# A change to a kernel

A Trainium2 kernel in Tile for eight cores. Each change is traced through the code before it is run; then its result is given, and at the end why.

## The inputs

From the reference program:

~~~python
D_MODEL = 2048
BATCH = 1
SEQ = 256
DEPTH = 1
N_MIXERS = 2
EPS = 1e-6
ML_HEADS = 8
ML_DQK = 128
ML_DV = 256
ML_CHUNK = 64
GATE_CAP = 15.0
SW_HEADS = 32
SW_KV_HEADS = 4
SW_HEAD_DIM = 64
SW_WINDOW = 128
SW_BLOCK = 128
D_FF = 5632
CONV_WIDTH = 3
kernel_name = "hybrid_mlstm_swa_convffn_adaln"
_drawn_inputs = setup_float32
def setup_float32(seed: int = 0) -> dict:
    key = jax.random.key(0)
    ks = jax.random.split(key, 24)
    D, F = D_MODEL, D_FF
    H = ML_HEADS
    ml_in = 2 * H * ML_DQK + 2 * H * ML_DV + 2 * H
    sw_in = (SW_HEADS + 2 * SW_KV_HEADS) * SW_HEAD_DIM
    def nrm(k, shape, scale):
        return jax.random.normal(k, shape, jnp.float32) * scale
    f_bias = jnp.linspace(3.0, 6.0, H, dtype=jnp.float32)
    gate_bias = jnp.concatenate([nrm(ks[4], (H,), 0.1), f_bias + nrm(ks[5], (H,), 0.1)])
    return {
        "x": nrm(ks[0], (BATCH, SEQ, D), 1.0),
        "c": nrm(ks[1], (BATCH, D), 1.0),
        "l0_w_mod": nrm(ks[2], (D, 6 * D), 0.5 * D ** -0.5),
        "l0_b_mod": nrm(ks[3], (6 * D,), 0.01),
        "l0_w_in": nrm(ks[6], (D, ml_in), D ** -0.5),
        "l0_gate_bias": gate_bias,
        "l0_h_norm": 1.0 + nrm(ks[7], (H * ML_DV,), 0.02),
        "l0_w_out": nrm(ks[8], (H * ML_DV, D), (H * ML_DV) ** -0.5),
        "l0_w_up": nrm(ks[9], (D, 2 * F), D ** -0.5),
        "l0_conv_w": nrm(ks[10], (CONV_WIDTH, 2 * F), CONV_WIDTH ** -0.5),
        "l0_conv_b": nrm(ks[11], (2 * F,), 0.01),
        "l0_w_down": nrm(ks[12], (F, D), F ** -0.5),
        "l1_w_mod": nrm(ks[13], (D, 6 * D), 0.5 * D ** -0.5),
        "l1_b_mod": nrm(ks[14], (6 * D,), 0.01),
        "l1_w_qkv": nrm(ks[15], (D, sw_in), D ** -0.5),
        "l1_q_norm": 1.0 + nrm(ks[16], (SW_HEAD_DIM,), 0.02),
        "l1_k_norm": 1.0 + nrm(ks[17], (SW_HEAD_DIM,), 0.02),
        "l1_sinks": nrm(ks[18], (SW_HEADS,), 1.0),
        "l1_w_out": nrm(ks[19], (SW_HEADS * SW_HEAD_DIM, D), (SW_HEADS * SW_HEAD_DIM) ** -0.5),
        "l1_w_up": nrm(ks[20], (D, 2 * F), D ** -0.5),
        "l1_conv_w": nrm(ks[21], (CONV_WIDTH, 2 * F), CONV_WIDTH ** -0.5),
        "l1_conv_b": nrm(ks[22], (2 * F,), 0.01),
        "l1_w_down": nrm(ks[23], (F, D), F ** -0.5),
    }
def setup_float32(seed=0):
    import zlib
    import numpy as np
    out = dict(_drawn_inputs(seed))
    spreads = {}
    factors = {'l0_b_mod': 4.938, 'l0_h_norm': 78.974, 'l0_conv_b': 87.613}
    for name, (base, spread) in spreads.items():
        noise = np.random.default_rng([zlib.crc32(name.encode()), seed]).standard_normal(out[name].shape)
        drawn = base * np.exp(spread * noise) if base else spread * noise
        out[name] = __import__('jax').numpy.asarray(drawn.astype(out[name].dtype))
    for name, factor in factors.items():
        out[name] = (out[name] * factor).astype(out[name].dtype)
    return out
def setup_inputs():
    return {k: jnp.asarray(v).astype(jnp.bfloat16) for k, v in setup_float32(0).items()}
~~~

## The kernel

This version passes the check below.

~~~python
import concourse.bass as bass
import concourse.tile as tile
from concourse import mybir
from concourse.masks import make_identity
BF = mybir.dt.bfloat16
F32 = mybir.dt.float32
ACT = mybir.ActivationFunctionType
ALU = mybir.AluOpType
D = 2048
S = 256
NH = 8
DK = 128
DV = 256
FF = 5632
FC = FF // 8
KT = D // 128
EPS = 1e-6
CAP = 15.0
GROUPS = [list(range(8))]
def input_shard_spec():
    return {}
def kernel(tc, ins, outs):
    nc = tc.nc
    with nc.allow_non_contiguous_dma(reason="per-core column slices"), nc.allow_low_precision(
        reason="bf16 operands"
    ):
        _body(tc, nc, ins, outs[0])
def _body(tc, nc, ins, out):
    x_d = ins["x"]
    w_mod = ins["l0_w_mod"]
    w_in = ins["l0_w_in"]
    w_out = ins["l0_w_out"]
    w_up = ins["l0_w_up"]
    w_down = ins["l0_w_down"]
    pe, act, dve, pool, sp = nc.tensor, nc.scalar, nc.vector, nc.gpsimd, nc.sync
    ET = mybir.EngineType
    with (
        tc.sbuf_pool(name="per", bufs=1) as per,
        tc.sbuf_pool(name="wk", bufs=2) as wk,
        tc.sbuf_pool(name="wmp", bufs=3) as wmp,
        tc.psum_pool(name="pm", bufs=5) as pm,
        tc.psum_pool(name="pt", bufs=3) as pt,
        tc.manual_schedule(engines={ET.PE, ET.Activation, ET.DVE, ET.Pool, ET.SP}),
    ):
        def P(shape, dt, name):
            return per.tile(shape, dt, name=name)
        ev0 = P([128, 8, 4], F32, "ev0")
        ev1 = [P([128, 8, 2, 128], BF, f"ev1_{h}") for h in range(2)]
        UC = [128, 129]
        NU = [2 * c + 2 for c in UC]
        ev2 = [P([128, 8, NU[h]], BF, f"ev2_{h}") for h in range(2)]
        ev3 = [[P([128, 8, 128], BF, f"ev3_{t}{h}") for h in range(2)] for t in range(2)]
        ev4 = [[P([128, 8, 128], BF, f"ev4_{t}{h}") for h in range(2)] for t in range(2)]
        shared = [ev0, *ev1, *ev2, *ev3[0], *ev3[1], *ev4[0], *ev4[1]]
        history = []
        def load(dst, src, depth=4):
            i = sp.dma_start(out=dst, in_=src)
            if len(history) >= depth:
                tc.add_manual_dep(i.ins, history[-depth], mybir.DependencyInfo(
                    mybir.DependencyClass.Sync, mybir.DependencyReason.DATA), reason="bounded load queue")
            history.append(i.ins.name)
        c16 = P([16, 128], BF, "c16")
        sp.dma_start(out=c16[:], in_=ins["c"][0, :].rearrange("(k p) -> k p", p=128))
        xr = per.tile([128, 2, D], BF, name="xr", tag="big8")
        def load_x(t):
            for h in range(2):
                load(xr[:, t, h * 1024:(h + 1) * 1024], x_d[0, t * 128:(t + 1) * 128, h * 1024:(h + 1) * 1024])
        load_x(0)
        load_x(1)
        pid = nc.partition_id(engines=[ET.SP, ET.Pool, ET.DVE])
        act.preload_act_table_set("natural_log_exp_and_others")
        wmod_v = w_mod.rearrange("(k p) (s n) -> p k s n", p=128, s=6)
        def load_mod(seg):
            w = wmp.tile([128, KT, 256], BF, name=f"wm{seg}", tag="wm")
            for k in range(0, KT, 4):
                load(w[:, k:k + 4, :], wmod_v[:, k:k + 4, seg, bass.ds(pid * 256, 256)])
            return w
        wsc1 = load_mod(1)
        wsh1 = load_mod(0)
        idb = P([128, 128], BF, "idb")
        make_identity(nc, idb[:])
        st = P([14, 128], BF, "st")
        pool.dma_start(out=st[0:12, :], in_=ins["l0_b_mod"].rearrange("(s n) -> s n", s=6)[:, bass.ds(pid * 256, 256)]
                       .rearrange("s (j p) -> s j p", p=128))
        pool.dma_start(out=st[12:14, :], in_=ins["l0_h_norm"][bass.ds(pid * 256, 256)].rearrange("(j p) -> j p", p=128))
        gb = P([128, 2], BF, "gb")
        pool.dma_start(out=gb[:], in_=ins["l0_gate_bias"].rearrange("(a h) -> a h", h=8)[:, bass.ds(pid, 1)]
                       .rearrange("a h -> (a h)").partition_broadcast(128))
        epst = P([128, 1], F32, "epst")
        dve.memset(epst[:], EPS)
        idf = P([128, 128], F32, "idf")
        make_identity(nc, idf[:])
        maskT = P([128, 128], BF, "maskT")
        dve.memset(maskT[:], 0.0)
        pool.affine_select(out=maskT[:], in_=maskT[:], compare_op=ALU.is_ge, fill=-30000.0,
                           base=0, pattern=[[1, 128]], channel_multiplier=-1)
        tri = P([128, 128], F32, "tri")
        dve.memset(tri[:], 1.0)
        pool.affine_select(out=tri[:], in_=tri[:], compare_op=ALU.is_ge, fill=0.0,
                           base=0, pattern=[[1, 128]], channel_multiplier=-1)
        zer = P([128, 512], BF, "zer")
        dve.memset(zer[:], 0.0)
        win_v = w_in.rearrange("(k p) n -> p k n", p=128)
        NV = 272
        win = per.tile([128, KT * 784], BF, name="win", tag="win")
        wvg = win[:, 0:KT * NV].rearrange("p (k n) -> p k n", k=KT)
        wqk = win[:, KT * NV:KT * (NV + 256)].rearrange("p (k a n) -> p k a n", k=KT, a=2)
        wo = win[:, KT * (NV + 256):KT * 784].rearrange("p (k n) -> p k n", k=KT)
        load(wvg[:, :, 256:272], win_v[:, :, 6144:6160])
        for k in range(0, KT, 4):
            load(wvg[:, k:k + 4, 0:256], win_v[:, k:k + 4, bass.ds(2048 + pid * 256, 256)])
        win_qk = win_v[:, :, 0:2048].rearrange("p k (a n) -> p k a n", a=2)
        for k in range(0, KT, 4):
            for a in range(2):
                load(wqk[:, k:k + 4, a, :], win_qk[:, k:k + 4, a, bass.ds(pid * 128, 128)])
        for k in range(0, KT, 4):
            load(wo[:, k:k + 4, :], win_v[:, k:k + 4, bass.ds(4096 + pid * 256, 256)])
        xs = P([128, 2, 256], BF, "xs")
        load(xs[:], x_d[0].rearrange("(t p) d -> p t d", p=128)[:, :, bass.ds(pid * 256, 256)])
        wout = P([128, KT, 256], BF, "wout")
        wout_v = w_out.rearrange("(k p) n -> p k n", p=128)
        for k in range(0, KT, 4):
            load(wout[:, k:k + 4, :], wout_v[:, k:k + 4, bass.ds(pid * 256, 256)])
        wmg1 = load_mod(2)
        wsc2 = load_mod(4)
        wsh2 = load_mod(3)
        wu = P([128, KT, 2, FC], BF, "wu")
        wup_v = w_up.rearrange("(k p) (a n) -> p k a n", p=128, a=2)
        for k in range(0, KT):
            load(wu[:, k, :, 0:256], wup_v[:, k, :, bass.ds(pid * FC, 256)], 6)
        for a in range(2):
            for k in range(0, KT, 2):
                load(wu[:, k:k + 2, a, 256:FC], wup_v[:, k:k + 2, a, bass.ds(pid * FC + 256, FC - 256)])
        wd = per.tile([128, 6, D], BF, name="wd", tag="win")
        for k in range(6):
            lo = 64 if k == 5 else 0
            for h in range(1 if lo else 2):
                w = D if lo else D // 2
                load(wd[lo:128, k, h * w:(h + 1) * w],
                     w_down[bass.ds(pid * FC + k * 128, 128 - lo), h * w:(h + 1) * w])
        wmg2 = load_mod(5)
        v1 = P([128, 2, 257], BF, "v1")
        aT = [P([128, 6, 128], BF, f"aT{t}") for t in range(2)]
        onesb = P([128, 1], BF, "onesb")
        onesf = P([128, 128], F32, "onesf")
        negf = P([1, 128], F32, "negf")
        with tc.collective(replica_groups=GROUPS, shared_outs=[b[:] for b in shared], sems=13) as cc:
            sems = list(cc.sems)
            def exchange(dst, src, pattern, rearrange=False):
                sem = sems.pop(0)
                kw = dict(rearrange=pattern) if rearrange else dict(repeat=pattern)
                cc.remote_dma_broadcast_einops(dst, src, remote_sem=sem, **kw)
                cc.wait_inc(sem, 16, acquire=[dst])
            pc = pt.tile([128, 16], BF, name="pc", tag="t")
            pe.transpose(pc[:], c16[:], idb[0:16, 0:16])
            ce = wk.tile([128, 16], F32, name="ce")
            act.activation(ce[:], pc[:], ACT.Exp, scale=-1.0)
            dve.tensor_scalar(ce[:], ce[:], 1.0, None, ALU.add)
            dve.reciprocal(ce[:], ce[:])
            sc = P([128, 16], BF, "sc")
            dve.tensor_tensor(sc[:], ce[:], pc[:], ALU.mult)
            dve.memset(onesf[:], 1.0)
            dve.memset(onesb[:], 1.0)
            dve.memset(negf[:], -1.0)
            dve.memset(v1[:, :, 256:257], 1.0)
            for t in range(2):
                dve.memset(aT[t][0:64, 5, :], 0.0)
            xnT = P([128, KT, S], BF, "xnT")
            def squares(t):
                ss = wk.tile([128, 2], F32, name="ss")
                for h in range(2):
                    junk = wk.tile([128, D // 2], BF, name="junk", bufs=1)
                    act.activation(junk[:], xr[:, t, h * 1024:(h + 1) * 1024], ACT.Square, accum_out=ss[:, h:h + 1])
                return ss
            def root(ss):
                s1 = wk.tile([128, 1], F32, name="s1")
                dve.tensor_tensor(s1[:], ss[:, 0:1], ss[:, 1:2], ALU.add)
                act.activation(s1[:], s1[:], ACT.Ln, scale=1.0 / D, bias=epst[:])
                act.activation(s1[:], s1[:], ACT.Exp, scale=-0.5)
                return s1
            def normalise(t, h, s1):
                dve.tensor_scalar(xr[:, t, h * 512:(h + 1) * 512], xr[:, t, h * 512:(h + 1) * 512], s1[:], None, ALU.mult)
            def trans(t, k):
                px = pt.tile([128, 4, 128], BF, name="px", tag="t")
                for i in range(4):
                    pe.transpose(px[:, i, :], xr[:, t, (k + i) * 128:(k + i + 1) * 128], idb[:])
                return px
            def evac_x(t, g, px):
                dve.tensor_copy(xnT[:, 4 * g:4 * g + 4, t * 128:(t + 1) * 128], px[:])
            s1 = root(squares(0))
            ss1 = squares(1)
            for g in range(4):
                normalise(0, g, s1)
            pxs0 = []
            for g in range(4):
                pxs0.append(trans(0, 4 * g))
                if g == 2:
                    s1 = root(ss1)
                if g > 0:
                    evac_x(0, g - 1, pxs0[g - 1])
            for g in range(4):
                normalise(1, g, s1)
                if g == 0:
                    evac_x(0, 3, pxs0[3])
            for g in range(4):
                evac_x(1, g, trans(1, 4 * g))
            cols = P([128, 14], F32, "cols")
            pst = pt.tile([128, 14], BF, name="pst", tag="t")
            pe.transpose(pst[:], st[:], idb[0:14, 0:14])
            dve.tensor_copy(cols[:], pst[:])
            dve.tensor_scalar(cols[:, 2:4], cols[:, 2:4], 1.0, None, ALU.add)
            dve.tensor_scalar(cols[:, 8:10], cols[:, 8:10], 1.0, None, ALU.add)
            def warm(n):
                pw = pt.tile([128, 512], F32, name="pw", tag="t")
                for _ in range(n):
                    pe.matmul(pw[:], idb[:], zer[:], start=True, stop=True)
            def gemv(w, dst, seg, fill=0):
                ps = [pm.tile([128, 1], F32, name="pg", tag="m") for _ in range(2)]
                for g in range(4):
                    for j in range(2):
                        for k in range(4 * g, 4 * g + 4):
                            pe.matmul(ps[j][:], w[:, k, j * 128:(j + 1) * 128], sc[:, k:k + 1], start=k == 0, stop=k == KT - 1)
                    if fill and g < 3:
                        warm(fill)
                for j in range(2):
                    dve.tensor_scalar(dst[:, j:j + 1], ps[j][:], cols[:, seg * 2 + j:seg * 2 + j + 1], None, ALU.add)
            mine0 = P([128, 4], F32, "mine0")
            gemv(wsc1, mine0[:, 2:4], 1)
            gemv(wsh1, mine0[:, 0:2], 0, 2)
            warm(10)
            exchange(ev0[:], mine0[:], "R p f -> S p R f")
            ccol = P([44, 128], BF, "ccol")
            pool.memset(ccol[:], 0.0)
            for j in range(4):
                src = (ins["l0_conv_w"][j] if j < 3 else ins["l0_conv_b"]).rearrange("(a f) -> a f", a=2)
                r0 = j * 11
                pool.dma_start(out=ccol[r0:r0 + 10, :], in_=src[:, bass.ds(pid * FC, 640)].rearrange("a (t p) -> a t p", p=128))
                pool.dma_start(out=ccol[r0 + 10:r0 + 11, :], in_=src[:, bass.ds(pid * FC + 640, 64)])
            hmT = xnT
            def modulate(eng, dst, src, k):
                r, j = k // 2, k % 2
                if eng is act:
                    act.activation(dst, src, ACT.Identity, scale=ev0[:, r, 2 + j:3 + j], bias=ev0[:, r, j:j + 1])
                else:
                    eng.tensor_scalar(dst, src, ev0[:, r, 2 + j:3 + j], ev0[:, r, j:j + 1], ALU.mult, ALU.add)
            pv = [pm.tile([128, NV], F32, name=f"pv{t}", tag="m") for t in range(2)]
            for k in range(KT):
                modulate(act if k % 3 == 2 else dve, hmT[:, k, :], xnT[:, k, :], k)
                for t in range(2):
                    pe.matmul(pv[t][:], hmT[:, k, t * 128:(t + 1) * 128], wvg[:, k, :], start=k == 0, stop=k == KT - 1)
            gq = P([128, 2, 2], F32, "gq")
            for t in range(2):
                dve.tensor_tensor(gq[:, t, :], pv[t][:, 256:272].rearrange("p (a h) -> p a h", a=2)[:, :, bass.ds(pid, 1)]
                                  .rearrange("p a h -> p (a h)"), gb[:], ALU.add)
            pq = [pm.tile([128, S], F32, name=f"pq{a}", tag="m") for a in range(2)]
            def qk_proj(g):
                for a in range(2):
                    for k in range(4 * g, 4 * g + 4):
                        pe.matmul(pq[a][:], wqk[:, k, a, :], hmT[:, k, :], start=k == 0, stop=k == KT - 1)
            qk_proj(0)
            gf = gq[:].rearrange("p t c -> p (t c)")
            ge = P([128, 4], F32, "ge")
            act.activation(ge[:], gf, ACT.Exp, scale=-2.0 / CAP)
            dve.tensor_scalar(ge[:], ge[:], 1.0, None, ALU.add)
            dve.reciprocal(ge[:], ge[:])
            gc = P([128, 2, 2], F32, "gc")
            dve.tensor_scalar(gc[:].rearrange("p t c -> p (t c)"), ge[:], 2 * CAP, -CAP, ALU.mult, ALU.add)
            ef = P([128, 2], F32, "ef")
            act.activation(ef[:], gc[:, :, 1], ACT.Exp, scale=-1.0)
            nlf = P([128, 2], F32, "nlf")
            act.activation(nlf[:], ef[:], ACT.Ln, bias=1.0)
            for t in range(2):
                act.activation(v1[:, t, 0:256], pv[t][:, 0:256], ACT.Copy)
            qk_proj(1)
            pcs = pt.tile([128, 2], F32, name="pcs", tag="t")
            pe.matmul(pcs[:, 0:1], tri[:], nlf[:, 0:1], start=True, stop=True)
            pe.matmul(pcs[:, 1:2], tri[:], nlf[:, 1:2], start=True, stop=False)
            pe.matmul(pcs[:, 1:2], onesf[:], nlf[:, 0:1], start=False, stop=True)
            acol = P([128, 2], F32, "acol")
            dve.tensor_tensor(acol[:], pcs[:], gc[:, :, 0], ALU.add)
            nF = P([128, 2], F32, "nF")
            dve.tensor_copy(nF[:], pcs[:])
            qk_proj(2)
            par = pt.tile([1, 256], F32, name="par", tag="t")
            for t in range(2):
                pe.transpose(par[:, t * 128:(t + 1) * 128], acol[:, t:t + 1], idf[:])
            arow = P([1, 256], F32, "arow")
            dve.tensor_copy(arow[:], par[:])
            mrow = P([1, 256], F32, "mrow")
            dve.tensor_tensor_scan(out=mrow[:], data0=arow[:], data1=arow[:], initial=0.0, op0=ALU.max, op1=ALU.max)
            qk_proj(3)
            qT = P([128, S], BF, "qT")
            kT = P([128, S], BF, "kT")
            act.activation(qT[:], pq[0][:], ACT.Copy)
            dve.tensor_scalar(kT[:], pq[1][:], DK ** -0.5, None, ALU.mult)
            dms = {}
            for t, s in ((0, 0), (1, 0), (1, 1)):
                pdm = pt.tile([128, 128], F32, name="pdm", tag="t")
                if s == t:
                    pe.matmul(pdm[:], idb[:], maskT[:], start=True, stop=False)
                pe.matmul(pdm[:], negf[:], mrow[:, t * 128:(t + 1) * 128], start=s != t, stop=True)
                dm = P([128, 128], F32, f"dm{t}{s}")
                act.activation(dm[:], pdm[:], ACT.Exp, bias=acol[:, s:s + 1])
                dms[t, s] = dm
            pcl = pt.tile([128, 2], F32, name="pcl", tag="t")
            for t in range(2):
                pe.transpose(pcl[:, t:t + 1], mrow[:, t * 128:(t + 1) * 128], idf[0:1, 0:1])
            em = P([128, 2], F32, "em")
            dve.tensor_tensor(em[:], nF[:], pcl[:], ALU.subtract)
            act.activation(em[:], em[:], ACT.Exp)
            po = [pm.tile([128, 2, 128], F32, name=f"po{t}", tag="m") for t in range(2)]
            def o_proj(t, ks, j):
                for k in ks:
                    pe.matmul(po[t][:, j, :], wo[:, k, j * 128:(j + 1) * 128], hmT[:, k, t * 128:(t + 1) * 128],
                              start=k == 0, stop=k == KT - 1)
            o_proj(0, range(KT // 2), 0)
            ptl = {}
            for t, s in ((0, 0), (1, 0), (1, 1)):
                psc = pt.tile([128, 128], F32, name="psc", tag="t")
                pe.matmul(psc[:], kT[:, s * 128:(s + 1) * 128], qT[:, t * 128:(t + 1) * 128], start=True, stop=True)
                w = P([128, 128], BF, f"ptl{t}{s}")
                dve.tensor_tensor(w[:], dms[t, s][:], psc[:], ALU.mult)
                ptl[t, s] = w
            o_proj(0, range(KT // 2, KT), 0)
            ogs = {}
            def numerator(t):
                pn = pm.tile([128, 257], F32, name="pn", tag="m")
                for s in range(t + 1):
                    pe.matmul(pn[:], ptl[t, s][:], v1[:, s, :], start=s == 0, stop=s == t)
                jk = wk.tile([128, 256], BF, name="jk")
                ssq = wk.tile([128, 1], F32, name="ssq")
                act.activation(jk[:], pn[:, 0:256], ACT.Square, accum_out=ssq[:])
                rd = wk.tile([128, 1], F32, name="rd")
                dve.tensor_scalar(rd[:], pn[:, 256:257], -1.0, em[:, t:t + 1], ALU.mult, ALU.max)
                dve.tensor_tensor(rd[:], rd[:], pn[:, 256:257], ALU.max)
                dve.reciprocal(rd[:], rd[:])
                m = wk.tile([128, 1], F32, name="msq")
                dve.tensor_scalar(m[:], rd[:], rd[:], 1.0 / DV, ALU.mult, ALU.mult)
                act.activation(m[:], ssq[:], ACT.Ln, scale=m[:], bias=epst[:])
                act.activation(m[:], m[:], ACT.Exp, scale=-0.5)
                og = wk.tile([128, 256], BF, name="og")
                dve.tensor_scalar(og[:], pn[:, 0:256], rd[:], m[:], ALU.mult, ALU.mult)
                ogs[t] = og
            ogT = {}
            def turn(t):
                pog = pt.tile([128, 2, 128], BF, name="pog", tag="t")
                for j in range(2):
                    pe.transpose(pog[:, j, :], ogs[t][:, j * 128:(j + 1) * 128], idb[:])
                w = P([128, 2, 128], BF, f"ogT{t}")
                for j in range(2):
                    dve.tensor_scalar(w[:, j, :], pog[:, j, :], cols[:, 12 + j:13 + j], None, ALU.mult)
                ogT[t] = w
            def gate(t):
                eo = wk.tile([128, 2, 128], F32, name="eo")
                act.activation(eo[:], po[t][:], ACT.Exp, scale=-1.0)
                act.activation(eo[:], eo[:], ACT.Ln, bias=1.0)
                sg = wk.tile([128, 2, 128], BF, name="sgo")
                act.activation(sg[:], eo[:], ACT.Exp, scale=-1.0)
                o1 = P([128, 2, 128], BF, f"o1_{t}")
                dve.tensor_tensor(o1[:], ogT[t][:], sg[:], ALU.mult)
                exchange(ev1[t][:], o1[:], "R p j f -> S p R j f")
            numerator(0)
            o_proj(0, range(KT // 2), 1)
            numerator(1)
            o_proj(0, range(KT // 2, KT), 1)
            turn(0)
            o_proj(1, range(KT), 0)
            gate(0)
            turn(1)
            o_proj(1, range(KT), 1)
            gate(1)
            xsT = P([128, 2, S], BF, "xsT")
            pxs = pt.tile([128, 2, S], BF, name="pxs", tag="t")
            for j in range(2):
                for t in range(2):
                    pe.transpose(pxs[:, j, t * 128:(t + 1) * 128], xs[:, t, j * 128:(j + 1) * 128], idb[:])
            dve.tensor_copy(xsT[:], pxs[:])
            ccols = P([128, 44], F32, "ccols")
            pcc = pt.tile([128, 44], BF, name="pcc", tag="t")
            pe.transpose(pcc[:], ccol[:], idb[0:44, 0:44])
            dve.tensor_copy(ccols[:], pcc[:])
            wsum = P([128, 11], F32, "wsum")
            dve.tensor_tensor(wsum[:], ccols[:, 0:11], ccols[:, 11:22], ALU.add)
            dve.tensor_tensor(wsum[:], wsum[:], ccols[:, 22:33], ALU.add)
            def cw(tap, ft):
                return ccols[:, tap * 11 + ft:tap * 11 + ft + 1]
            g1 = P([128, 2], F32, "g1")
            sc2 = P([128, 2], F32, "sc2")
            g2 = P([128, 2], F32, "g2")
            x1T = [P([128, 2, 128], F32, f"x1T{t}") for t in range(2)]
            hf = [P([128, NU[t]], BF, f"hf{t}") for t in range(2)]
            x1 = [P([128, 256], F32, f"x1_{t}") for t in range(2)]
            py = []
            def w_out_proj(t):
                p = pm.tile([128, 2, 128], F32, name="py", tag="m")
                for j in range(2):
                    for k in range(KT):
                        pe.matmul(p[:, j, :], wout[:, k, j * 128:(j + 1) * 128], ev1[t][:, k // 2, k % 2, :],
                                  start=k == 0, stop=k == KT - 1)
                py.append(p)
            def residual_sum(t):
                u = UC[t]
                sq = wk.tile([128, 2, 128], BF, name="sq")
                prs = pt.tile([128, 1], F32, name="prs", tag="t")
                for j in range(2):
                    dve.scalar_tensor_tensor(x1T[t][:, j, :], py[t][:, j, :], g1[:, j:j + 1],
                                             xsT[:, j, t * 128:(t + 1) * 128], ALU.mult, ALU.add)
                    act.activation(sq[:, j, :], x1T[t][:, j, :], ACT.Square)
                for j in range(2):
                    pe.matmul(prs[:], sq[:, j, :], onesb[:], start=j == 0, stop=j == 1)
                dve.tensor_copy(hf[t][:, 2 * u:2 * u + 1], prs[:])
                dve.tensor_tensor(hf[t][:, 2 * u + 1:2 * u + 2], prs[:], hf[t][:, 2 * u:2 * u + 1], ALU.subtract)
            def send_hf(t):
                u = UC[t]
                for j in range(2):
                    dve.tensor_scalar(hf[t][:, j * u:j * u + 128], x1T[t][:, j, :], sc2[:, j:j + 1], None, ALU.mult)
                exchange(ev2[t][:], hf[t][:], "R p f -> S p R f")
            def residual(t):
                pxx = pt.tile([128, 256], F32, name="pxx", tag="t")
                for j in range(2):
                    pe.transpose(pxx[:, j * 128:(j + 1) * 128], x1T[t][:, j, :], idf[:])
                act.activation(x1[t][:], pxx[:], ACT.Copy)
            rb = [P([128, 128], F32, f"rb{t}") for t in range(2)]
            def rstd(t):
                u = UC[t]
                tot = wk.tile([128, 1], F32, name="tot")
                dve.reduce_sum(tot[:], ev2[t][:, :, 2 * u:2 * u + 2], axis=mybir.AxisListType.XY)
                if t == 0:
                    act.activation(tot[:], tot[:], ACT.Ln, scale=1.0 / D, bias=epst[:])
                    act.activation(tot[:], tot[:], ACT.Exp, scale=-0.5)
                    y = tot
                else:
                    I32 = mybir.dt.int32
                    v = wk.tile([128, 1], F32, name="nv")
                    dve.tensor_scalar(v[:], tot[:], 1.0 / D, EPS, ALU.mult, ALU.add)
                    y = wk.tile([128, 1], F32, name="ny")
                    sh = wk.tile([128, 1], I32, name="nsh")
                    dve.tensor_scalar(sh[:], v[:].bitcast(I32), 1, None, ALU.logical_shift_right)
                    dve.tensor_scalar(y[:].bitcast(I32), sh[:], -1, 0x5F3759DF, ALU.mult, ALU.add)
                    w = wk.tile([128, 1], F32, name="nw")
                    for _ in range(3):
                        dve.tensor_tensor(w[:], y[:], y[:], ALU.mult)
                        dve.tensor_scalar(w[:], w[:], v[:], -0.5, ALU.mult, ALU.mult)
                        dve.scalar_tensor_tensor(y[:], w[:], 1.5, y[:], ALU.add, ALU.mult)
                dg = wk.tile([128, 128], F32, name="dg")
                dve.tensor_scalar(dg[:], idf[:], y[:], None, ALU.mult)
                prb = pt.tile([128, 128], F32, name="prb", tag="t")
                pe.matmul(prb[:], onesf[:], dg[:], start=True, stop=True)
                act.activation(rb[t][:], prb[:], ACT.Copy)
            w_out_proj(0)
            gemv(wmg1, g1[:], 2)
            residual_sum(0)
            w_out_proj(1)
            residual_sum(1)
            gemv(wsc2, sc2[:], 4)
            send_hf(0)
            residual(0)
            residual(1)
            sh2 = P([128, 2], F32, "sh2")
            gemv(wsh2, sh2, 3)
            dve.tensor_copy(hf[1][:, 0:258].rearrange("p (j n) -> p j n", j=2)[:, :, 128:129].rearrange("p j n -> p (j n)"), sh2[:])
            send_hf(1)
            wux = P([128, KT, 2, 64], BF, "wux")
            zz = [P([128, 2 + S], BF, f"zz{ft}") for ft in range(11)]
            bs = P([128, 11], F32, "bs")
            pus = {}
            gates = {}
            def mm_up(t, ft, k):
                u = UC[t]
                if ft < 10:
                    a, i = ft // 5, ft % 5
                    w = wu[:, k, a, i * 128:(i + 1) * 128]
                else:
                    w = wux[:, k].rearrange("p a n -> p (a n)")
                pe.matmul(pus[t, ft][:], w, ev2[t][:, k // 2, (k % 2) * u:(k % 2) * u + u], start=k == 0, stop=k == KT - 1)
            def new_up(t, ft):
                pus[t, ft] = pm.tile([128, UC[t]], F32, name="pu", tag="m")
            def evac(t, ft):
                pu, z = pus[t, ft], zz[ft]
                dve.tensor_tensor(z[:, 2 + t * 128:130 + t * 128], pu[:, 0:128], rb[t][:], ALU.mult)
                if t == 1:
                    act.activation(z[:, 0:2], pu[:, 128:129].to_broadcast([128, 2]), ACT.Copy, scale=-1.0)
                    act.activation(bs[:, ft:ft + 1], pu[:, 128:129], ACT.Identity, scale=wsum[:, ft:ft + 1], bias=cw(3, ft))
                    ac = wk.tile([128, S], F32, name="ac", bufs=3)
                    act.activation(ac[:], z[:, 2:258], ACT.Identity, scale=cw(2, ft), bias=bs[:, ft:ft + 1])
                    acs[ft] = ac
            acs = {}
            pending = []
            def conv():
                if not pending:
                    return
                ft = pending.pop(0)
                z, ac = zz[ft], acs[ft]
                for tap in (1, 0):
                    dve.scalar_tensor_tensor(ac[:], z[:, tap:tap + S], cw(tap, ft), ac[:], ALU.mult, ALU.add)
                if ft < 5:
                    sg = P([128, S], BF, f"sg{ft}")
                    act.activation(sg[:], ac[:], ACT.Silu)
                    gates[ft] = sg
                elif ft < 10:
                    for t in range(2):
                        dve.tensor_tensor(aT[t][:, ft - 5, :], gates[ft - 5][:, t * 128:(t + 1) * 128],
                                          ac[:, t * 128:(t + 1) * 128], ALU.mult)
                else:
                    sg = P([128, S], BF, "sg5")
                    act.activation(sg[64:128, :], ac[0:64, :], ACT.Silu)
                    for t in range(2):
                        dve.tensor_tensor(aT[t][64:128, 5, :], sg[64:128, t * 128:(t + 1) * 128],
                                          ac[64:128, t * 128:(t + 1) * 128], ALU.mult)
            def up_group(t, fts, chase):
                if chase:
                    for ft in fts:
                        new_up(t, ft)
                    for k in range(KT):
                        for ft in fts:
                            mm_up(t, ft, k)
                        if fts[0] == 0 and k == 3:
                            rstd(0)
                            act.preload_act_table_set("silu_and_others")
                        if fts[0] == 0 and k == 13:
                            rstd(1)
                    for ft in fts:
                        evac(t, ft)
                        conv()
                    return
                for ft in fts:
                    new_up(t, ft)
                    for k in range(KT):
                        mm_up(t, ft, k)
                    evac(t, ft)
                    conv()
                    pending.append(ft)
            up_group(0, [0, 5, 1, 6], True)
            up_group(1, [0, 5, 1, 6], False)
            for k in range(0, KT, 4):
                dve.tensor_copy(wux[:, k:k + 4, 0], wu[:, k:k + 4, 0, 640:704])
            up_group(0, [2, 3, 4], True)
            up_group(1, [2, 3, 4], False)
            for k in range(0, KT, 4):
                dve.tensor_copy(wux[:, k:k + 4, 1], wu[:, k:k + 4, 1, 640:704])
            up_group(0, [7, 8, 9, 10], True)
            dve.memset(wd[0:64, 5, :], 0.0)
            up_group(1, [7, 8, 9, 10], False)
            conv()
            part_ = per.tile([128, 2, 2, 8, 128], BF, name="part", tag="big8")
            part = [[part_[:, t, h] for h in range(2)] for t in range(2)]
            g2b = P([128, 256], F32, "g2b")
            def down_bank(t, h, q, ks, pd):
                for k in ks:
                    rhs = wd[:, k, q * 1024:(q + 1) * 1024].rearrange("p (s c) -> p s c", s=4)[:, :, h * 128:(h + 1) * 128]
                    pe.matmul(pd[:].rearrange("p (s c) -> p s c", s=4), aT[t][:, k, :], rhs, start=k == 0, stop=k == 5)
            def down_out(t, h, q, pd):
                dst = part[t][h][:, 4 * q:4 * q + 4, :].rearrange("p s c -> p (s c)")
                if q:
                    act.activation(dst, pd[:], ACT.Copy)
                else:
                    dve.tensor_copy(dst, pd[:])
            def send_part(t, h):
                exchange(ev3[t][h][:], part[t][h], "R p S f -> S p R f", rearrange=True)
            def final(t, h):
                pf = pt.tile([128, 128], F32, name="pf", tag="t")
                for r in range(8):
                    pe.matmul(pf[:], idb[:], ev3[t][h][:, r, :], start=r == 0, stop=r == 7)
                f1 = wk.tile([128, 128], F32, name="f1")
                dve.tensor_tensor(f1[:], pf[:], g2b[:, h * 128:(h + 1) * 128], ALU.mult)
                fin = P([128, 128], BF, f"fin{t}{h}")
                dve.tensor_tensor(fin[:], f1[:], x1[t][:, h * 128:(h + 1) * 128], ALU.add)
                exchange(ev4[t][h][:], fin[:], "R p f -> S p R f")
                sp.dma_start(out=out[0, t * 128:(t + 1) * 128, :].rearrange("p (r j c) -> p r j c", r=8, j=2)[:, :, h, :],
                             in_=ev4[t][h][:])
            banks = [(h, q, pm.tile([128, 512], F32, name="pd", tag="m")) for h in range(2) for q in range(2)]
            for k in range(6):
                for h, q, pd in banks:
                    down_bank(0, h, q, [k], pd)
            for h, q, pd in banks:
                down_out(0, h, q, pd)
                if q:
                    send_part(0, h)
            gemv(wmg2, g2[:], 5)
            pgb = pt.tile([128, 256], F32, name="pgb", tag="t")
            for j in range(2):
                pe.matmul(pgb[:, j * 128:(j + 1) * 128], g2[:, j:j + 1].to_broadcast([128, 128]), idf[:], start=True, stop=True)
            dve.tensor_copy(g2b[:], pgb[:])
            for h in range(2):
                for q in range(2):
                    pd = pm.tile([128, 512], F32, name="pd", tag="m")
                    down_bank(1, h, q, range(6), pd)
                    down_out(1, h, q, pd)
                send_part(1, h)
                if h == 0:
                    final(0, 0)
                    final(0, 1)
            final(1, 0)
            final(1, 1)
~~~

## The check

Each version is built for the chip and then run in the instruction-level simulator with its race detector on. The run must end, and the outputs must be finite and agree with the reference within bounds. A version can fail by a data race, a semaphore race, a deadlock, NaN or inf, wrong values, a read of memory that it has not written, or a refusal by the build. The simulator fills memory that was never written with NaN and refuses most reads of bytes that still belong to an earlier tile. Tile gives a tile its slot at its first write; tiles of one tag take their slots in the order in which the code first writes them, while other ready work may be reordered; a deadlock over slots is found when the kernel is built. The race detector takes semaphore waits and drains, with what follows from them, as order. Queue order serves between TensorE's matmuls and transposes, except in the row-tile case below; on another engine it does not order a compute instruction's write after an earlier compute instruction's read, whatever the distance. It also counts as data races, when nothing orders them, two engines on one PSUM bank and 32-partition quadrant, reads included; two matmuls from different row tiles of one tiling mode into one bank and quadrant; and two Pool instructions in which different Q7 cores both read or both write the same 16 partitions, the cores being counted from each operand's start partition. A wait on an engine's compute instruction covers its earlier compute instructions. Most reads of SBUF or PSUM bytes last written under another tensor's name are refused, padding included.

## Change 1, to the kernel above

~~~diff
--- before.py
+++ after.py
@@ -139,8 +139,8 @@
                 load(wd[lo:128, k, h * w:(h + 1) * w],
                      w_down[bass.ds(pid * FC + k * 128, 128 - lo), h * w:(h + 1) * w])
         wmg2 = load_mod(5)
-        v1 = P([128, 2, 257], BF, "v1")
-        aT = [P([128, 6, 128], BF, f"aT{t}") for t in range(2)]
+        v1 = P([128, 2, 256], BF, "v1")
+        aT = P([128, 6, S], BF, "aT")
         onesb = P([128, 1], BF, "onesb")
         onesf = P([128, 128], F32, "onesf")
         negf = P([1, 128], F32, "negf")
@@ -162,10 +162,12 @@
             dve.memset(onesf[:], 1.0)
             dve.memset(onesb[:], 1.0)
             dve.memset(negf[:], -1.0)
-            dve.memset(v1[:, :, 256:257], 1.0)
-            for t in range(2):
-                dve.memset(aT[t][0:64, 5, :], 0.0)
+            dve.memset(aT[0:64, 5, :], 0.0)
             xnT = P([128, KT, S], BF, "xnT")
+            def warm(n):
+                pw = pt.tile([128, 512], F32, name="pw", tag="t")
+                for _ in range(n):
+                    pe.matmul(pw[:], idb[:], zer[:], start=True, stop=True)
             def squares(t):
                 ss = wk.tile([128, 2], F32, name="ss")
                 for h in range(2):
@@ -187,6 +189,7 @@
                 return px
             def evac_x(t, g, px):
                 dve.tensor_copy(xnT[:, 4 * g:4 * g + 4, t * 128:(t + 1) * 128], px[:])
+            warm(6)
             s1 = root(squares(0))
             ss1 = squares(1)
             for g in range(4):
@@ -202,6 +205,7 @@
                 normalise(1, g, s1)
                 if g == 0:
                     evac_x(0, 3, pxs0[3])
+            warm(2)
             for g in range(4):
                 evac_x(1, g, trans(1, 4 * g))
             cols = P([128, 14], F32, "cols")
@@ -210,24 +214,18 @@
             dve.tensor_copy(cols[:], pst[:])
             dve.tensor_scalar(cols[:, 2:4], cols[:, 2:4], 1.0, None, ALU.add)
             dve.tensor_scalar(cols[:, 8:10], cols[:, 8:10], 1.0, None, ALU.add)
-            def warm(n):
-                pw = pt.tile([128, 512], F32, name="pw", tag="t")
-                for _ in range(n):
-                    pe.matmul(pw[:], idb[:], zer[:], start=True, stop=True)
-            def gemv(w, dst, seg, fill=0):
+            def gemv(w, dst, seg):
                 ps = [pm.tile([128, 1], F32, name="pg", tag="m") for _ in range(2)]
                 for g in range(4):
                     for j in range(2):
                         for k in range(4 * g, 4 * g + 4):
                             pe.matmul(ps[j][:], w[:, k, j * 128:(j + 1) * 128], sc[:, k:k + 1], start=k == 0, stop=k == KT - 1)
-                    if fill and g < 3:
-                        warm(fill)
                 for j in range(2):
                     dve.tensor_scalar(dst[:, j:j + 1], ps[j][:], cols[:, seg * 2 + j:seg * 2 + j + 1], None, ALU.add)
             mine0 = P([128, 4], F32, "mine0")
             gemv(wsc1, mine0[:, 2:4], 1)
-            gemv(wsh1, mine0[:, 0:2], 0, 2)
-            warm(10)
+            gemv(wsh1, mine0[:, 0:2], 0)
+            warm(5)
             exchange(ev0[:], mine0[:], "R p f -> S p R f")
             ccol = P([44, 128], BF, "ccol")
             pool.memset(ccol[:], 0.0)
@@ -253,11 +251,12 @@
                 dve.tensor_tensor(gq[:, t, :], pv[t][:, 256:272].rearrange("p (a h) -> p a h", a=2)[:, :, bass.ds(pid, 1)]
                                   .rearrange("p a h -> p (a h)"), gb[:], ALU.add)
             pq = [pm.tile([128, S], F32, name=f"pq{a}", tag="m") for a in range(2)]
-            def qk_proj(g):
-                for a in range(2):
-                    for k in range(4 * g, 4 * g + 4):
-                        pe.matmul(pq[a][:], wqk[:, k, a, :], hmT[:, k, :], start=k == 0, stop=k == KT - 1)
-            qk_proj(0)
+            def qk_proj(u0, u1):
+                for u in range(u0, u1):
+                    for a in range(2):
+                        for k in range(2 * u, 2 * u + 2):
+                            pe.matmul(pq[a][:], wqk[:, k, a, :], hmT[:, k, :], start=k == 0, stop=k == KT - 1)
+            qk_proj(0, 3)
             gf = gq[:].rearrange("p t c -> p (t c)")
             ge = P([128, 4], F32, "ge")
             act.activation(ge[:], gf, ACT.Exp, scale=-2.0 / CAP)
@@ -270,8 +269,7 @@
             nlf = P([128, 2], F32, "nlf")
             act.activation(nlf[:], ef[:], ACT.Ln, bias=1.0)
             for t in range(2):
-                act.activation(v1[:, t, 0:256], pv[t][:, 0:256], ACT.Copy)
-            qk_proj(1)
+                act.activation(v1[:, t, :], pv[t][:, 0:256], ACT.Copy)
             pcs = pt.tile([128, 2], F32, name="pcs", tag="t")
             pe.matmul(pcs[:, 0:1], tri[:], nlf[:, 0:1], start=True, stop=True)
             pe.matmul(pcs[:, 1:2], tri[:], nlf[:, 1:2], start=True, stop=False)
@@ -280,19 +278,13 @@
             dve.tensor_tensor(acol[:], pcs[:], gc[:, :, 0], ALU.add)
             nF = P([128, 2], F32, "nF")
             dve.tensor_copy(nF[:], pcs[:])
-            qk_proj(2)
+            qk_proj(3, 5)
             par = pt.tile([1, 256], F32, name="par", tag="t")
             for t in range(2):
                 pe.transpose(par[:, t * 128:(t + 1) * 128], acol[:, t:t + 1], idf[:])
-            arow = P([1, 256], F32, "arow")
-            dve.tensor_copy(arow[:], par[:])
             mrow = P([1, 256], F32, "mrow")
-            dve.tensor_tensor_scan(out=mrow[:], data0=arow[:], data1=arow[:], initial=0.0, op0=ALU.max, op1=ALU.max)
-            qk_proj(3)
-            qT = P([128, S], BF, "qT")
-            kT = P([128, S], BF, "kT")
-            act.activation(qT[:], pq[0][:], ACT.Copy)
-            dve.tensor_scalar(kT[:], pq[1][:], DK ** -0.5, None, ALU.mult)
+            dve.tensor_tensor_scan(out=mrow[:], data0=par[:], data1=par[:], initial=0.0, op0=ALU.max, op1=ALU.max)
+            qk_proj(5, 7)
             dms = {}
             for t, s in ((0, 0), (1, 0), (1, 1)):
                 pdm = pt.tile([128, 128], F32, name="pdm", tag="t")
@@ -302,18 +294,25 @@
                 dm = P([128, 128], F32, f"dm{t}{s}")
                 act.activation(dm[:], pdm[:], ACT.Exp, bias=acol[:, s:s + 1])
                 dms[t, s] = dm
+            qk_proj(7, 8)
             pcl = pt.tile([128, 2], F32, name="pcl", tag="t")
             for t in range(2):
                 pe.transpose(pcl[:, t:t + 1], mrow[:, t * 128:(t + 1) * 128], idf[0:1, 0:1])
             em = P([128, 2], F32, "em")
             dve.tensor_tensor(em[:], nF[:], pcl[:], ALU.subtract)
+            qT = P([128, S], BF, "qT")
+            kT = P([128, S], BF, "kT")
+            act.activation(qT[:], pq[0][:], ACT.Copy)
             act.activation(em[:], em[:], ACT.Exp)
-            po = [pm.tile([128, 2, 128], F32, name=f"po{t}", tag="m") for t in range(2)]
-            def o_proj(t, ks, j):
-                for k in ks:
-                    pe.matmul(po[t][:, j, :], wo[:, k, j * 128:(j + 1) * 128], hmT[:, k, t * 128:(t + 1) * 128],
-                              start=k == 0, stop=k == KT - 1)
-            o_proj(0, range(KT // 2), 0)
+            dve.tensor_scalar(kT[:], pq[1][:], DK ** -0.5, None, ALU.mult)
+            po_ = [pm.tile([128, 2, 128], F32, name=f"po{t}", tag="m") for t in range(2)]
+            po = [[p[:, j, :] for j in range(2)] for p in po_]
+            def o_proj(t, k0, k1):
+                for k in range(k0, k1):
+                    for j in range(2):
+                        pe.matmul(po[t][j], wo[:, k, j * 128:(j + 1) * 128], hmT[:, k, t * 128:(t + 1) * 128],
+                                  start=k == 0, stop=k == KT - 1)
+            o_proj(0, 0, 5)
             ptl = {}
             for t, s in ((0, 0), (1, 0), (1, 1)):
                 psc = pt.tile([128, 128], F32, name="psc", tag="t")
@@ -321,25 +320,32 @@
                 w = P([128, 128], BF, f"ptl{t}{s}")
                 dve.tensor_tensor(w[:], dms[t, s][:], psc[:], ALU.mult)
                 ptl[t, s] = w
-            o_proj(0, range(KT // 2, KT), 0)
+            o_proj(0, 5, 12)
+            pn = [pm.tile([128, 256], F32, name=f"pn{t}", tag="m") for t in range(2)]
+            pden = pt.tile([128, 2], F32, name="pden", tag="t")
+            ssq = P([128, 2], F32, "ssq")
+            for t in range(2):
+                for s in range(t + 1):
+                    pe.matmul(pden[:, t:t + 1], ptl[t, s][:], onesb[:], start=s == 0, stop=s == t)
+                for s in range(t + 1):
+                    pe.matmul(pn[t][:], ptl[t, s][:], v1[:, s, :], start=s == 0, stop=s == t)
+                jk = wk.tile([128, 256], BF, name="jk")
+                act.activation(jk[:], pn[t][:], ACT.Square, accum_out=ssq[:, t:t + 1])
+            o_proj(0, 12, 16)
+            rd = P([128, 2], F32, "rd")
+            dve.scalar_tensor_tensor(rd[:], pden[:], -1.0, em[:], ALU.mult, ALU.max)
+            dve.tensor_tensor(rd[:], rd[:], pden[:], ALU.max)
+            dve.reciprocal(rd[:], rd[:])
+            msq = P([128, 2], F32, "msq")
+            dve.tensor_tensor(msq[:], rd[:], rd[:], ALU.mult)
+            dve.tensor_tensor(msq[:], msq[:], ssq[:], ALU.mult)
+            act.activation(msq[:], msq[:], ACT.Ln, scale=1.0 / DV, bias=epst[:])
+            act.activation(msq[:], msq[:], ACT.Exp, scale=-0.5)
+            dve.tensor_tensor(rd[:], rd[:], msq[:], ALU.mult)
             ogs = {}
-            def numerator(t):
-                pn = pm.tile([128, 257], F32, name="pn", tag="m")
-                for s in range(t + 1):
-                    pe.matmul(pn[:], ptl[t, s][:], v1[:, s, :], start=s == 0, stop=s == t)
-                jk = wk.tile([128, 256], BF, name="jk")
-                ssq = wk.tile([128, 1], F32, name="ssq")
-                act.activation(jk[:], pn[:, 0:256], ACT.Square, accum_out=ssq[:])
-                rd = wk.tile([128, 1], F32, name="rd")
-                dve.tensor_scalar(rd[:], pn[:, 256:257], -1.0, em[:, t:t + 1], ALU.mult, ALU.max)
-                dve.tensor_tensor(rd[:], rd[:], pn[:, 256:257], ALU.max)
-                dve.reciprocal(rd[:], rd[:])
-                m = wk.tile([128, 1], F32, name="msq")
-                dve.tensor_scalar(m[:], rd[:], rd[:], 1.0 / DV, ALU.mult, ALU.mult)
-                act.activation(m[:], ssq[:], ACT.Ln, scale=m[:], bias=epst[:])
-                act.activation(m[:], m[:], ACT.Exp, scale=-0.5)
+            for t in range(2):
                 og = wk.tile([128, 256], BF, name="og")
-                dve.tensor_scalar(og[:], pn[:, 0:256], rd[:], m[:], ALU.mult, ALU.mult)
+                dve.tensor_scalar(og[:], pn[t][:], rd[:, t:t + 1], None, ALU.mult)
                 ogs[t] = og
             ogT = {}
             def turn(t):
@@ -350,25 +356,26 @@
                 for j in range(2):
                     dve.tensor_scalar(w[:, j, :], pog[:, j, :], cols[:, 12 + j:13 + j], None, ALU.mult)
                 ogT[t] = w
-            def gate(t):
+            sgs = {}
+            def gate_exp(t):
                 eo = wk.tile([128, 2, 128], F32, name="eo")
-                act.activation(eo[:], po[t][:], ACT.Exp, scale=-1.0)
+                act.activation(eo[:], po_[t][:], ACT.Exp, scale=-1.0)
                 act.activation(eo[:], eo[:], ACT.Ln, bias=1.0)
                 sg = wk.tile([128, 2, 128], BF, name="sgo")
                 act.activation(sg[:], eo[:], ACT.Exp, scale=-1.0)
+                sgs[t] = sg
+            def gate_out(t):
                 o1 = P([128, 2, 128], BF, f"o1_{t}")
-                dve.tensor_tensor(o1[:], ogT[t][:], sg[:], ALU.mult)
+                dve.tensor_tensor(o1[:], ogT[t][:], sgs[t][:], ALU.mult)
                 exchange(ev1[t][:], o1[:], "R p j f -> S p R j f")
-            numerator(0)
-            o_proj(0, range(KT // 2), 1)
-            numerator(1)
-            o_proj(0, range(KT // 2, KT), 1)
+            gate_exp(0)
+            o_proj(1, 0, 8)
             turn(0)
-            o_proj(1, range(KT), 0)
-            gate(0)
+            gate_out(0)
+            o_proj(1, 8, 16)
             turn(1)
-            o_proj(1, range(KT), 1)
-            gate(1)
+            gate_exp(1)
+            gate_out(1)
             xsT = P([128, 2, S], BF, "xsT")
             pxs = pt.tile([128, 2, S], BF, name="pxs", tag="t")
             for j in range(2):
@@ -447,6 +454,7 @@
                 prb = pt.tile([128, 128], F32, name="prb", tag="t")
                 pe.matmul(prb[:], onesf[:], dg[:], start=True, stop=True)
                 act.activation(rb[t][:], prb[:], ACT.Copy)
+            warm(4)
             w_out_proj(0)
             gemv(wmg1, g1[:], 2)
             residual_sum(0)
@@ -460,11 +468,16 @@
             gemv(wsh2, sh2, 3)
             dve.tensor_copy(hf[1][:, 0:258].rearrange("p (j n) -> p j n", j=2)[:, :, 128:129].rearrange("p j n -> p (j n)"), sh2[:])
             send_hf(1)
+            warm(6)
             wux = P([128, KT, 2, 64], BF, "wux")
             zz = [P([128, 2 + S], BF, f"zz{ft}") for ft in range(11)]
             bs = P([128, 11], F32, "bs")
             pus = {}
             gates = {}
+            pool.memset(wd[0:64, 5, :], 0.0)
+            for a in range(2):
+                for k in range(0, KT, 4):
+                    pool.tensor_copy(wux[:, k:k + 4, a], wu[:, k:k + 4, a, 640:704])
             def mm_up(t, ft, k):
                 u = UC[t]
                 if ft < 10:
@@ -498,15 +511,11 @@
                     act.activation(sg[:], ac[:], ACT.Silu)
                     gates[ft] = sg
                 elif ft < 10:
-                    for t in range(2):
-                        dve.tensor_tensor(aT[t][:, ft - 5, :], gates[ft - 5][:, t * 128:(t + 1) * 128],
-                                          ac[:, t * 128:(t + 1) * 128], ALU.mult)
+                    dve.tensor_tensor(aT[:, ft - 5, :], gates[ft - 5][:], ac[:], ALU.mult)
                 else:
                     sg = P([128, S], BF, "sg5")
                     act.activation(sg[64:128, :], ac[0:64, :], ACT.Silu)
-                    for t in range(2):
-                        dve.tensor_tensor(aT[t][64:128, 5, :], sg[64:128, t * 128:(t + 1) * 128],
-                                          ac[64:128, t * 128:(t + 1) * 128], ALU.mult)
+                    dve.tensor_tensor(aT[64:128, 5, :], sg[64:128, :], ac[64:128, :], ALU.mult)
             def up_group(t, fts, chase):
                 if chase:
                     for ft in fts:
@@ -528,27 +537,27 @@
                     for k in range(KT):
                         mm_up(t, ft, k)
                     evac(t, ft)
-                    conv()
-                    pending.append(ft)
+                    if t == 1:
+                        conv()
+                        pending.append(ft)
             up_group(0, [0, 5, 1, 6], True)
             up_group(1, [0, 5, 1, 6], False)
-            for k in range(0, KT, 4):
-                dve.tensor_copy(wux[:, k:k + 4, 0], wu[:, k:k + 4, 0, 640:704])
             up_group(0, [2, 3, 4], True)
             up_group(1, [2, 3, 4], False)
-            for k in range(0, KT, 4):
-                dve.tensor_copy(wux[:, k:k + 4, 1], wu[:, k:k + 4, 1, 640:704])
-            up_group(0, [7, 8, 9, 10], True)
-            dve.memset(wd[0:64, 5, :], 0.0)
-            up_group(1, [7, 8, 9, 10], False)
+            up_group(0, [7, 8], True)
+            up_group(1, [7, 8], False)
+            for ft in (10, 9):
+                up_group(0, [ft], False)
+                up_group(1, [ft], False)
             conv()
             part_ = per.tile([128, 2, 2, 8, 128], BF, name="part", tag="big8")
             part = [[part_[:, t, h] for h in range(2)] for t in range(2)]
             g2b = P([128, 256], F32, "g2b")
+            KD = [0, 1, 2, 3, 5, 4]
             def down_bank(t, h, q, ks, pd):
                 for k in ks:
                     rhs = wd[:, k, q * 1024:(q + 1) * 1024].rearrange("p (s c) -> p s c", s=4)[:, :, h * 128:(h + 1) * 128]
-                    pe.matmul(pd[:].rearrange("p (s c) -> p s c", s=4), aT[t][:, k, :], rhs, start=k == 0, stop=k == 5)
+                    pe.matmul(pd[:].rearrange("p (s c) -> p s c", s=4), aT[:, k, t * 128:(t + 1) * 128], rhs, start=k == KD[0], stop=k == KD[-1])
             def down_out(t, h, q, pd):
                 dst = part[t][h][:, 4 * q:4 * q + 4, :].rearrange("p s c -> p (s c)")
                 if q:
@@ -566,10 +575,11 @@
                 fin = P([128, 128], BF, f"fin{t}{h}")
                 dve.tensor_tensor(fin[:], f1[:], x1[t][:, h * 128:(h + 1) * 128], ALU.add)
                 exchange(ev4[t][h][:], fin[:], "R p f -> S p R f")
-                sp.dma_start(out=out[0, t * 128:(t + 1) * 128, :].rearrange("p (r j c) -> p r j c", r=8, j=2)[:, :, h, :],
-                             in_=ev4[t][h][:])
+                with tc.If(pid == 0):
+                    sp.dma_start(out=out[0, t * 128:(t + 1) * 128, :].rearrange("p (r j c) -> p r j c", r=8, j=2)[:, :, h, :],
+                                 in_=ev4[t][h][:])
             banks = [(h, q, pm.tile([128, 512], F32, name="pd", tag="m")) for h in range(2) for q in range(2)]
-            for k in range(6):
+            for k in KD:
                 for h, q, pd in banks:
                     down_bank(0, h, q, [k], pd)
             for h, q, pd in banks:
@@ -584,7 +594,7 @@
             for h in range(2):
                 for q in range(2):
                     pd = pm.tile([128, 512], F32, name="pd", tag="m")
-                    down_bank(1, h, q, range(6), pd)
+                    down_bank(1, h, q, KD, pd)
                     down_out(1, h, q, pd)
                 send_part(1, h)
                 if h == 0:
~~~

### Trace

1. The diff's hunks in order, with what each touches:
 - `v1` loses its ones column (257 to 256), and the two `aT` tiles become one [128, 6, 256].
 - The `v1` ones memset goes. The `aT` memset covers both halves, and `warm` moves up.
 - `warm(6)`, `warm(2)`, and `warm(5)` in place of `warm(10)`; the gemv `fill` is dropped (tag "t" tiles).
 - `qk_proj` runs in units of two k, still on banks `pq[0]` and `pq[1]`.
 - The scan reads `par` (PSUM) twice and `arow` goes. `qT` and `kT` move later.
 - `po_` keeps one [128, 2, 128] F32 tile per t, and `o_proj` puts j inside k.
 - `numerator` becomes batched code with `pden`, `pn`, `ssq`, `rd` and `msq`. `gate` splits in two.
 - `warm(4)` and `warm(6)` are added. Pool takes over the `wd` memset and the `wux` copies.
 - `conv`, `up_group` order, `KD` and `down_bank` change. The output store goes under `tc.If(pid == 0)`.

2. `aT`: `dve.memset(aT[0:64, 5, :], 0.0)` fills the lower half of k=5, `aT[64:128, 5, :]` comes from ft 10, and `aT[:, ft - 5, :]` fills k=0..4 from ft 5..9. `down_bank` reads columns t*128 to t*128+128. Every byte has a writer under the name `aT`.

3. `warm` writes `pw`, which nobody reads, from `idb` and `zer`, both written earlier in the code. Tag "t" has three slots. At `warm(6)` only `pc` precedes it, and `pc` is released after `sc`. At `warm(2)` the `px` tiles each have an `evac_x` already written. No slot is held by something later, so this closes.

4. `qk_proj(0,3)`, `(3,5)`, `(5,7)`, `(7,8)` cover u=0..7, hence k=0..15. First trip: a=0 with k=0,1, then a=1 with k=0,1. Does a=1's start clear a=0's bits? `pq` is two separate `pm.tile` allocations, and PSUM tiles are padded to a bank, so the two groups lie in different banks. The stop at k=15 comes before `qT` and `kT` read. Correct.

5. Scan: `data0=par[:], data1=par[:]`. Is the pair of PSUM tensor inputs harmful? The Trainium skill's PSUM page says that a VectorE instruction with two PSUM tensor inputs reads the second as zeros, with no error. The state would then be max(max(a, state), 0). With `initial=0.0` the state is never below 0, so the running maximum is the same either way. Values survive; a refusal by the builder is possible, but no printed line shows one.

6. `o_proj`: `po_` holds `pm.tile([128, 2, 128], F32)`, 1024 bytes per partition, so j=0 (columns 0..127) and j=1 (columns 128..255) lie in one bank. The new loop is `for k in range(k0, k1): for j in range(2)` with `start=k == 0`. Do both groups keep their partial sums?
 - k=0, j=0: start clears the bank's bits, writes columns 0..127 and sets their bits.
 - k=0, j=1: start again. The Trainium skill's PSUM page gives the zero region as the whole 2 KiB bank times the written quadrants. M is 128, so all four quadrants are covered and the bits of columns 0..127 are cleared, data kept. Columns 128..255 are then written and set.
 - k=1, j=0: no start, bits clear, so the product overwrites the k=0 partial and sets the bits.
 - k=1, j=1: bits set, so it adds.
 - k=8 and k=15: both add.
 The result for j=0 is the sum over k=1..15, with k=0's 128 contraction rows missing; j=1 is whole. The same happens for t=1 in `o_proj(1, 0, 8)`. The old code ran all k of j=0 before j=1 began, so no group was open at the second start. TensorE order is program order, so every schedule does this, and it is no race.

7. Does the loss reach the output? `gate_exp` reads `po_[t]` whole: Exp, Ln, Exp give sigmoid. With one sixteenth of the terms gone, the logit is off by about a quarter of its spread, which shifts a gate near 0.5 by roughly 0.05 for half the columns. `l0_h_norm` carries a factor of 78.974, so the mixer branch is large beside x. `o1` goes to all cores by `ev1`, through `wout` to `x1T` and on to the output. All values stay finite, since sigmoid is bounded.

8. Batched numerator: `pden` column 0 finishes (s=0, start and stop) before column 1 starts, so the second start clears bits of a closed group only. `pn0` and `pn1` have banks of their own. Slots of tag "m" are `po0`, `pn0`, `pn1`, `po1` with `pq` leaving: within five. `rd` = 1/max(-den, den, em), and `msq` = (rd²·ssq/DV + eps)^-0.5, matching the old form. `scalar_tensor_tensor` has `pden` as its only PSUM input.

9. Pool: `pool.memset(wd[0:64, 5, :])` touches partitions 0..63, while the load with `lo = 64` writes 64..127. The `wux` copies start at partition 0 on both operands, so each Q7 core keeps to its own partitions. All are SBUF. `wux` is complete (k=0..15, a=0,1) before ft 10 reads it.

10. `conv` by hand: group one leaves [6], which the chase of [2,3,4] pops; the next t=1 group leaves [4], popped in the [7,8] chase; then 8 remains, popped at (1,[10]); 10 is popped at (1,[9]); the last `conv()` takes 9. All eleven are served, and gates 0..4 precede their partners. `KD` starts at 0 and stops at 4, each k once.

11. `tc.If(pid == 0)`: `pid` was made for SP, Pool and DVE, and the store is SP's. Cores 1..7 leave `out` unwritten. Which cores' output the check reads is not among the printed lines, nor is how the If is lowered. The thirteen semaphores still match 1+2+2+4+4 exchanges.

12. Weighing: step 6 is certain on every schedule and likely raises no error by itself. Steps 5 and 11 are only possibilities of an earlier refusal or of unwritten output. The forecast is finite outputs that miss the reference, because the second start in a shared bank discards the k=0 partial of j=0.

Verdict before the run: it gives wrong values (chance of passing: 4 in 100).

### Result

The version was refused by the build.

~~~text
AssertionError: tensor_tensor_scan: data0 and data1 cannot both be in PSUM
~~~

## Trying a fix

Step 5 found the scan and foresaw a refusal: the message's `data0` and `data1` are both `par`. One must leave PSUM; a broadcast -1.0 from `negf` cannot alter a non-negative state and needs no copy. Step 6's lost partial is mended too: only the bank's first matmul may start.

~~~diff
--- before.py
+++ after.py
@@ -284,5 +284,5 @@
                 pe.transpose(par[:, t * 128:(t + 1) * 128], acol[:, t:t + 1], idf[:])
             mrow = P([1, 256], F32, "mrow")
-            dve.tensor_tensor_scan(out=mrow[:], data0=par[:], data1=par[:], initial=0.0, op0=ALU.max, op1=ALU.max)
+            dve.tensor_tensor_scan(out=mrow[:], data0=par[:], data1=negf[:, 0:1].to_broadcast([1, 256]), initial=0.0, op0=ALU.max, op1=ALU.max)
             qk_proj(5, 7)
             dms = {}
@@ -312,5 +312,5 @@
                     for j in range(2):
                         pe.matmul(po[t][j], wo[:, k, j * 128:(j + 1) * 128], hmT[:, k, t * 128:(t + 1) * 128],
-                                  start=k == 0, stop=k == KT - 1)
+                                  start=k == 0 and j == 0, stop=k == KT - 1)
             o_proj(0, 0, 5)
             ptl = {}
~~~

The scan now has one PSUM input, and max with -1.0 leaves its running maximum unchanged from 0.0. In `o_proj` the single start clears the bank, so j=1 overwrites at k=0 and both halves then add through k=15. No tile is added. Remaining risks are a refusal of the zero-step scan operand and the store under `tc.If(pid == 0)`, whose lowering and checked core are not printed. A pass is more likely than not. Chance of passing: 68 in 100.

The patched version stopped with an error in the simulator.

~~~text
concourse.bass_interp.WorkerFailure: Worker process crashed during simulation: 1 (exit code 1), 2 (exit code 1), 3 (exit code 1), 4 (exit code 1), 5 (exit code 1), 6 (exit code 1), 7 (exit code 1), 8 (exit code 1)
Worker 1 raised RuntimeError: I-661: start=False matmul into po0_602 outside an open accumulation group in that PSUM bank (none started, already stopped, or the data belongs to another group): missing start=True?
(The other workers' errors are in this exception's `raised`, and on stderr.)
~~~

### A second try, on top of the first

The refusal over the scan is gone; the patch for step 6 fell short. Worker 1 reports a start=False matmul into `po0_602` outside an open accumulation group. With `start=k == 0 and j == 0`, k=0, j=0 opens a group on columns 0..127 only; the next matmul, k=0, j=1, writes columns 128..255 without a start. Cleared bits would make it overwrite, but the simulator wants a start for those columns, and that start would clear j=0's bits. A repair must let both groups start without sharing a bank. Four tiles of 128 columns, each padded to its own bank, do so and keep the change's k-outer order. `gate_exp` then reads the two halves separately. The other message text is cut; the remaining workers likely report the same.

~~~diff
--- before.py
+++ after.py
@@ -306,11 +306,10 @@
             act.activation(em[:], em[:], ACT.Exp)
             dve.tensor_scalar(kT[:], pq[1][:], DK ** -0.5, None, ALU.mult)
-            po_ = [pm.tile([128, 2, 128], F32, name=f"po{t}", tag="m") for t in range(2)]
-            po = [[p[:, j, :] for j in range(2)] for p in po_]
+            po = [[pm.tile([128, 128], F32, name=f"po{t}{j}", tag="m") for j in range(2)] for t in range(2)]
             def o_proj(t, k0, k1):
                 for k in range(k0, k1):
                     for j in range(2):
-                        pe.matmul(po[t][j], wo[:, k, j * 128:(j + 1) * 128], hmT[:, k, t * 128:(t + 1) * 128],
-                                  start=k == 0 and j == 0, stop=k == KT - 1)
+                        pe.matmul(po[t][j][:], wo[:, k, j * 128:(j + 1) * 128], hmT[:, k, t * 128:(t + 1) * 128],
+                                  start=k == 0, stop=k == KT - 1)
             o_proj(0, 0, 5)
             ptl = {}
@@ -360,5 +359,6 @@
             def gate_exp(t):
                 eo = wk.tile([128, 2, 128], F32, name="eo")
-                act.activation(eo[:], po_[t][:], ACT.Exp, scale=-1.0)
+                for j in range(2):
+                    act.activation(eo[:, j, :], po[t][j][:], ACT.Exp, scale=-1.0)
                 act.activation(eo[:], eo[:], ACT.Ln, bias=1.0)
                 sg = wk.tile([128, 2, 128], BF, name="sgo")
~~~

Each j now starts and stops in its own bank, so no start touches another group's bits. The risk is tag "m" with five slots: `po00`, `po01`, `pn0`, `pn1` and `po10` fill them, and `po11` waits for a release by the `og` reads or `gate_exp(0)`. Neither needs `o_proj(1, 0, 8)`, so no cycle arises. The store under `tc.If(pid == 0)` remains untested, since the run stopped before it; a pass is still likelier. Chance of passing: 77 in 100.

The patched version passed the check.

The passing run confirms that four one-bank tiles and the -1.0 scan operand satisfy the build and the simulator; it was not run on a chip. It cures both faults and keeps k outside j. It costs two extra tag "m" tiles and one more activation per t, and `po11` must wait for a slot. No run tested a hunk alone.

"Only the bank's first matmul may start" and "A repair must let both groups start without sharing a bank" are too strong: as before the change, j=1 could start there after j=0 stops. That the other workers report the same was a guess. So was the claim that k=0, j=1 was refused for want of a start on its columns: the message names neither k nor j, and the first try also kept j=0's stop at k=15, which comes before j=1's last start=False matmul. No run tried one start with one stop at the end of both halves.

## Why change 1 failed

The rule is the builder's: a `tensor_tensor_scan` takes at most one of its two data inputs from PSUM. The Trainium skill's page on PSUM has the fact behind it: a VectorE instruction given two PSUM tensor inputs reads the second as zeros. Before the change, `dve.tensor_copy(arow[:], par[:])` moved the row to SBUF first.

The second fault, which the build never reached, has its own rule: two accumulation groups open at once in one bank and quadrant cannot both start. The simulator further refused a start=False matmul outside an open group here: the first try, which dropped the second start but kept both stops, was stopped by that test. By the zero region its sums would have been whole, since j=1 finds its bits cleared at k=0 and overwrites; the stop shows no wrong value. The old loop ran j=0 to its stop before j=1 started.

On a chip. The build refuses this version, so no program exists and nothing reaches a chip.

The trace in hindsight. Step 5 went wrong. It cited the limit of one PSUM tensor input, then closed with "Values survive; a refusal by the builder is possible, but no printed line shows one." It let the harmless value settle the step. The removed `arow` copy was the line that had kept the scan legal. The builder checks this pair before any value exists, so step 12 ranked it below step 6 wrongly.

Step 6's fault agrees with the skill's zero region, and the patched version, which separates the groups, passes. No run shows its effect on values. The I-661 stop shows that the simulator also tracks open groups, so "raises no error by itself" in step 12 is unproven.

Step 8 counts `po0` and `po1` as one slot each, correct for the failing version; the patched version takes two for each t.

To carry over. When a change removes a PSUM-to-SBUF copy and feeds the PSUM tile straight to a VectorE instruction, count that instruction's PSUM tensor inputs: two breaks the engine's limit, and for `tensor_tensor_scan` the build refuses it, even where the values would come out right. When a change interleaves two accumulation groups, do not let both start in one bank and quadrant: for instance, give each its own bank or finish one first. Merely dropping the second start, with both stops kept, did not pass the simulator here.
